# Hybrid layer: latent-attention heads and a gated state-space branch, merged by projection

A Trainium2 kernel in raw Bass, and a series of changes to it. Each change is traced through the code, then its result is given.

The kernel normalises and transposes the input, then projects it in groups of 256 columns through a four-slot weight ring that the sync queue fills, Activation rounds to a high part and Pool splits into a low part. The tensor engine accumulates each group in PSUM with three matmuls per tile, and Activation evacuates the first twelve groups through `ev` to DRAM scratch. The state-space branch works in 4 batches of 8 pairs of channel groups: weights in `cw` are transposed into `mats`, multiplied with `u2` into `states`, scanned on the vector engine, and turned into outputs by a Toeplitz product. Latent attention over 8 heads, a gated linear unit and an output projection follow. The engines are ordered only by hand-placed semaphores, most of which count completed instructions or DMAs of one kind.

## The inputs

The reference program's inputs, by name, type and shape:

~~~text
x: float32 [1, 512, 2048]
positions: int32 [1, 512]
norm_pre: float32 [1, 2048]
norm_post: float32 [1, 2048]
w_in: float32 [1, 2048, 3904]
q_norm: float32 [1, 512]
w_uq: float32 [1, 512, 1536]
kv_norm: float32 [1, 256]
w_ukv: float32 [1, 256, 2048]
ssm_a_re: float32 [1, 64, 64]
ssm_a_im: float32 [1, 64, 64]
ssm_b_re: float32 [1, 64, 64, 16]
ssm_b_im: float32 [1, 64, 64, 16]
ssm_c_re: float32 [1, 64, 16, 64]
ssm_c_im: float32 [1, 64, 16, 64]
ssm_d: float32 [1, 1024]
ssm_log_step: float32 [1, 64]
w_glu: float32 [1, 1024, 2048]
w_out: float32 [1, 2048, 2048]
~~~

## The kernel

This version passes the check below. Parts that the changes do not touch are left out, as marked.

~~~python
from contextlib import ExitStack
import concourse.bass as bass
from concourse import mybir
F32 = mybir.dt.float32
F32R = mybir.dt.float32r
I32 = mybir.dt.int32
ALU = mybir.AluOpType
ACT = mybir.ActivationFunctionType
AX = mybir.AxisListType
P = 128
SEQ = 512
D = 2048
HEADS = 8
NOPE = 128
ROPE = 64
QR = 512
KVR = 256
CH = 1024
GC = 16
STATES = 64
PAIRS = CH // GC // 2
L = 8
NQ = SEQ // L
KT = D // P
TT = SEQ // P
EPS = 1e-6
SCALE = 1.0 / float(NOPE + ROPE) ** 0.5
TWO_PI = 6.283185307179586
PI_A, PI_B, PI_C = 6.28125, 0.0019350051879882812, 3.0199159819e-07
ROUND = 12582912.0
PI_SAFE = 3.1415925
HALF_PI = 1.5707963267948966
COL_CKV = QR
COL_KR = QR + KVR
COL_GM = COL_KR + ROPE
COL_U = COL_GM + CH
COL_GS = COL_U + CH
UNIT = 1024
RING = 4
GRP = 256
BATCH = 8
NB = PAIRS // BATCH
PADK = (L - 1) * GC + P
N_U, N_GM, N_GS, N_CQ, N_CKV, N_KR = 0, 4, 8, 12, 14, 15
W_KR = 4 * N_KR
W_KN = W_KR + 1
W_V = W_KN + 2
W_Q = W_V + 2
W_ROPE = W_Q + 4
W_GLU = W_ROPE + 2
W_OUT = W_GLU + 16
W_END = W_OUT + 32
C_ID, C_MASK, C_FREQ, C_SIGN, C_COLS = 0, P, 2 * P, 2 * P + 1, 2 * P + 2
(R_ARE, R_AIM, R_STEP, R_ZR, R_ZI, R_ER, R_TH, R_V, R_N, R_R, R_M, R_S, R_C, R_S2, R_NR, R_NI, R_X, R_Y,
 R_DEN, R_FR, R_FI) = range(21)
def hybrid_layer(nc, a, out):
    ctx = ExitStack()
    with ctx:
        def sb(name, shape, dt=F32, scope=ctx):
            return scope.enter_context(nc.sbuf_tensor(name, shape, dt))
        def sem(name):
            return ctx.enter_context(nc.semaphore(name))
        u_dram = nc.dram_tensor("u_scratch", [CH, SEQ], F32, kind="Internal").ap()
        gm_dram = nc.dram_tensor("gate_mla_scratch", [CH, SEQ], F32, kind="Internal").ap()
        gs_dram = nc.dram_tensor("gate_ssm_scratch", [CH, SEQ], F32, kind="Internal").ap()
        y_dram = nc.dram_tensor("y_scratch", [CH, SEQ], F32, kind="Internal").ap()
        taps_dram = nc.dram_tensor("taps_scratch", [2 * GC, PAIRS, PADK], F32, kind="Internal").ap()
# ... lines 68 to 141 left out
        part3.close()
        og = sb("og", [P, TT, D], F32, part2)
        xr = sb("xr", [P, TT, D], F32, part2)
        g_post = sb("g_post", [P, D], F32, part2)
        part2.close()
        ps = ctx.enter_context(nc.psum_tensor("ps", [P, 8, 512], F32))
        class Sems:
            pass
        S = Sems()
        NAMES = """consts_in g_pre_in prm_in bc_in pos_in hi_done lo_done w_used const_done x_sq x_rms x_rinv
            x_normed xT_done xhi_done xlo_done prm_links prmT_done ls_ready step_done z_ready z_acts angle_ready
            trig_done rope_angle rope_trig ctT_done b_done proj_done proj_evac ev_done ev_stored cwr_step cwi_step
            bxT_done bx_ready u2_in vin_done vin_evac scan_step bd_done taps_done taps_step taps_ready taps_stored
            zero_stored toep_in y_done y_ready y_stored lat_sq lat_sum lat_ssq lat_rms lat_link lat_normed
            lat_hi_done lat_lo_done kr_evac kr_link kr_done head_done head_evac rope_mul rope_done yhi_done ylo_done
            glu_done sig_done glu_val glu_prod ghi_done glo_done s_done s_link s_max exp_done den_done p_done
            pT_done pT_evac o_done o_gated ohi_done olo_done out_done out_sq og_done fin_sum fin_root fin_inv
            fin_done xr_in g_post_in out_stored"""
        for name in NAMES.split():
            S.__dict__[name] = sem(name)
        x_in = [sem(f"x_in{t}") for t in range(TT)]
        w_in = [sem(f"w_in{s}") for s in range(RING)]
        yraw_in = [sem(f"yraw_in{s}") for s in range(2)]
        gs_in = [sem(f"gs_in{s}") for s in range(2)]
        gm_in = [sem(f"gm_in{s}") for s in range(2)]
        block = ctx.enter_context(nc.Block())
        def unit_in(w, col):
            u = w % 4
            return a["w_in"][u * 512:(u + 1) * 512, bass.ds(col, GRP)].rearrange("(k p) n -> p k n", p=P)
        def pieces(w):
            return 1 if w < W_KN or w >= W_OUT else 4 if W_ROPE <= w < W_GLU else 2
        def loaded(w):
            return 16 * sum(pieces(x) for x in range(w % RING, w + 1, RING))
        def tiles_of(w):
            return 4 if w < W_Q else 2
        def used(w):
            if W_KN <= w < W_GLU:
                return S.head_done, sum(tiles_of(x) for x in range(W_KN, w + 1))
            return S.w_used, w + 1 - (W_GLU - W_KN if w >= W_GLU else 0)
        def load(sp, slot, src, turn, first=False):
            if not first:
                sp.wait_ge(S.lo_done, 4 * turn + (slot - 3))
            sp.dma_start(stage[:, slot, :].rearrange("p (k n) -> p k n", k=src.shape[1]), src
                         ).then_inc(w_in[slot], 16)
        def split_hi(act, slot, turn):
            act.wait_ge(w_in[slot], 16 * turn + 16)
            act.wait_ge(S.w_used, 4 * turn + (slot - 3))
            round_unit(act, slot)
        def split_hi_at(act, w):
            act.wait_ge(w_in[w % RING], loaded(w))
            if w >= RING:
                act.wait_ge(*used(w - RING))
            round_unit(act, w % RING)
        def round_unit(act, slot):
            act.activation(w_hi[:, slot, :], stage[:, slot, :], ACT.Copy).then_inc(S.hi_done, 1)
        def split_lo(pool, slot, turn):
            pool.wait_ge(S.hi_done, 4 * turn + (slot + 1))
            pool.tensor_tensor(w_lo[:, slot, :], stage[:, slot, :], w_hi[:, slot, :].bitcast(F32),
                               ALU.subtract).then_inc(S.lo_done, 1)
        def split_lo_at(pool, w):
            split_lo(pool, w % RING, w // RING)
        def three(pe, o, s_hi, s_lo, m_hi, m_lo, start, stop):
            pe.matmul(o, s_hi, m_hi, start=start, stop=False)
            pe.matmul(o, s_hi, m_lo, start=False, stop=False)
            return pe.matmul(o, s_lo, m_hi, start=False, stop=stop)
        def x_rows(ap, t, jj):
            return ap.rearrange("(q j) d -> j q d", j=L)[2 * t + jj]
        def natural(ap):
            return ap.rearrange("p (q j) -> p j q", j=L)
        def steps(ap):
            return ap.rearrange("p (j q) -> p j q", j=L)
# ... lines 213 to 215 left out
        def _(sp):
            def load_x(t):
                for jj in range(2):
                    sp.dma_start(xt[64 * jj:64 * jj + 64, t, :], x_rows(a["x"], t, jj)).then_inc(x_in[t], 16)
            def load_w(w, col):
                load(sp, w % 4, unit_in(w, col), w // 4, first=w < 4)
# ... lines 222 to 229 left out
            sp.dma_start(araw[:, 1, :], a["ssm_a_im"].rearrange("(g h) n -> g (h n)", h=2)).then_inc(S.prm_in, 16)
            sp.dma_start(lsraw[:, :], a["ssm_log_step"].rearrange("a (g h) -> (a g) h", h=2)).then_inc(S.prm_in, 16)
            sp.dma_start(draw[:, :], a["ssm_d"].rearrange("a (g c) -> (a g) c", c=2 * GC)).then_inc(S.prm_in, 16)
            for i, (g, n) in enumerate((("q_norm", 4), ("kv_norm", 2))):
                sp.dma_start(g_lat[:, 4 * i:4 * i + n], a[g].rearrange("a (k p) -> p (a k)", p=P)).then_inc(S.prm_in, 16)
            sp.wait_ge(S.xT_done, 16)
            for i, n in enumerate(("ssm_b_re", "ssm_b_im")):
                sp.dma_start(braw[:, i], a[n].rearrange("(g h) n c -> (h n) g c", h=2)).then_inc(S.bc_in, 16)
            for i, n in enumerate(("ssm_c_re", "ssm_c_im")):
                sp.dma_start(craw[:, i], a[n].rearrange("(b g) c n -> (g c) b n", b=BATCH)).then_inc(S.bc_in, 16)
            sp.dma_start(pos[:, :], a["positions"].to_broadcast([P, SEQ])).then_inc(S.pos_in, 16)
            for w in range(4, 8):
                load_w(w, COL_U + GRP)
            def load_u2(b):
                for r in range(L):
                    src = u_dram[bass.ds(b * (2 * BATCH * GC), 2 * BATCH * GC), (L - 1 - r) * NQ:(L - r) * NQ]
                    sp.dma_start(u2[GC * r:GC * r + GC], src.rearrange("(g c) q -> c g q", c=GC)).then_inc(S.u2_in, 16)
            with sp.Fori(0, 2) as i:
                for par in range(2):
                    for u in range(4):
                        col = (COL_GM - COL_U - 2 * GRP) * i + (COL_U + 2 * GRP + par * GRP)
                        load(sp, u, unit_in(u, col), 2 * i + (2 + par))
            sp.wait_ge(S.ev_stored, 16 * 4)
            with sp.Fori(0, 2) as i:
                for par in range(2):
                    sp.wait_ge(S.vin_evac, 4 * i + (2 * par + 1))
                    load_u2(2 * i + par)
                    for u in range(4):
                        col = (COL_GS - COL_GM - 2 * GRP) * i + (COL_GM + 2 * GRP + par * GRP)
                        load(sp, u, unit_in(u, col), 2 * i + (6 + par))
            sp.wait_ge(S.vin_done, NB)
            load_u2(0)
            sp.dma_start(taps_dram[:, :, 0:PADK - P],
                         zeros[:, :].unsqueeze(1).to_broadcast([2 * GC, PAIRS, PADK - P])).then_inc(S.zero_stored, 16)
            with sp.Fori(0, 2) as i:
                for par in range(2):
# ... lines 266 to 268 left out
            def load_toeplitz(b):
                sp.wait_ge(S.taps_ready, 2 * b + 2)
                sp.dma_start(taps_dram[:, b * BATCH:(b + 1) * BATCH, PADK - P:PADK], taps).then_inc(S.taps_stored, 16)
                sp.wait_ge(S.taps_stored, 16 * b + 16)
                if b == 0:
                    sp.wait_ge(S.zero_stored, 16)
                if b == 0:
                    sp.wait_ge(S.vin_done, NB)
                else:
                    sp.wait_ge(S.y_done, b)
                dst = mats[:, :, :].rearrange("p (g h) n -> p h g n", h=2)
                for r in range(L):
# ... lines 281 to 312 left out
            def load_gs(m):
                sp.wait_ge(S.glu_prod, m - 1) if m >= 2 else None
                sp.dma_start(lat[:, 4 + m % 2], gs_dram[P * m:P * m + P]).then_inc(gs_in[m % 2], 16)
            def load_gm(h):
                if h < 2:
                    sp.wait_ge(S.glu_prod, 7 + h)
                else:
                    sp.wait_ge(S.o_gated, h - 1)
                sp.dma_start(lat[:, 4 + h % 2], gm_dram[P * h:P * h + P]).then_inc(gm_in[h % 2], 16)
# ... lines 322 to 352 left out
        def _(act):
            def x_tile(t):
                for k in range(4):
                    act.wait_ge(S.xT_done, 4 * t + k + 1)
                    act.activation(h_hi[:, 4 * k:4 * k + 4, P * t:P * t + P],
                                   ps[:, 4 * ((t + 1) % 2) + k].rearrange("p (k n) -> p k n", k=4),
                                   ACT.Copy).then_inc(S.xhi_done, 1)
            act.wait_ge(S.const_done, 2)
            for t in range(TT):
                act.wait_ge(x_in[t], 32)
                if t:
                    act.wait_ge(S.x_sq, t)
                act.activation(junk[:, :], xt[:, t, :], ACT.Square, accum_out=small[:, 0, t:t + 1]).then_inc(S.x_sq, 1)
                act.wait_ge(S.x_sq, t + 1)
                act.activation(small[:, 1, t:t + 1], small[:, 0, t:t + 1], ACT.Sqrt, bias=eps[:, :],
                               scale=1.0 / D).then_inc(S.x_rms, 1)
                if t:
                    x_tile(t - 1)
                    split_hi_at(act, t - 1)
            x_tile(TT - 1)
            split_hi_at(act, 3)
            act.wait_ge(S.ls_ready, 2)
            act.activation(prm[:, R_STEP], prm[:, R_STEP], ACT.Exp).then_inc(S.step_done, 1)
            act.wait_ge(S.z_ready, 2)
            act.activation(prm[:, R_ER], prm[:, R_ZR], ACT.Exp).then_inc(S.z_acts, 1)
            act.activation(prm[:, R_TH], prm[:, R_ZR], ACT.Tanh, scale=0.5).then_inc(S.z_acts, 1)
            act.wait_ge(S.angle_ready, 1)
            act.activation(prm[:, R_S], prm[:, R_R], ACT.Sin).then_inc(S.trig_done, 1)
            act.activation(prm[:, R_C], prm[:, R_M], ACT.Sin).then_inc(S.trig_done, 1)
            act.wait_ge(S.rope_angle, 1)
            act.activation(sin[:, :], ang[:, 2], ACT.Sin).then_inc(S.rope_trig, 1)
            act.activation(cos[:, :], ang[:, 3], ACT.Sin).then_inc(S.rope_trig, 1)
            def evacuate(n, par, func, dram, row):
                act.wait_ge(S.w_used, 4 * n + 4)
                for m in range(2):
                    act.activation(ev[:, m], ps[:, 2 * par + m], func).then_inc(S.proj_evac, 1)
                act.wait_ge(S.proj_evac, 2 * n + 2)
                act.dma_start(dram[bass.ds(row, GRP)].rearrange("(m p) n -> p m n", p=P), ev[:, :, :]
                              ).then_inc(S.ev_stored, 16)
                act.wait_ge(S.ev_stored, 16 * n + 16)
            for n0, func, dram in ((N_U, ACT.Copy, u_dram), (N_GM, ACT.Silu, gm_dram), (N_GS, ACT.Silu, gs_dram)):
                with act.Fori(0, 2) as i:
                    for par in range(2):
                        for u in range(4):
                            split_hi(act, u, 2 * i + (n0 + par + 1))
                        evacuate(2 * i + (n0 + par), par, func, dram, (2 * GRP) * i + par * GRP)
            def gelu(b):
                act.wait_ge(S.y_done, b + 1)
                if b:
                    act.wait_ge(S.y_stored, 16 * L * b)
                for m in range(2):
                    act.activation(yb[:, :, :].rearrange("p (g h) q -> p h g q", h=2)[:, m],
                                   ps[:, 6 + m].rearrange("p (g q) -> p g q", q=NQ),
                                   ACT.Gelu_apprx_tanh).then_inc(S.y_ready, 1)
                act.wait_ge(S.y_ready, 2 * b + 2)
                dst = y_dram[2 * BATCH * GC * b:2 * BATCH * GC * (b + 1)].rearrange("(g c) (j q) -> j c g q", c=GC, j=L)
                for j in range(L):
                    act.dma_start(dst[j], yb[GC * j:GC * j + GC]).then_inc(S.y_stored, 16)
            def latent(n, first, consumed):
                act.wait_ge(S.w_used, 4 * n + 4)
                act.wait_ge(*consumed)
                for m in range(2):
                    bank = ps[:, 2 * (n % 2) + m]
                    act.activation(natural(ev[:, m]), steps(bank), ACT.Square).then_inc(S.lat_sq, 1)
                    act.activation(natural(lat[:, first + m]), steps(bank), ACT.Copy).then_inc(S.proj_evac, 1)
# ... lines 418 to 437 left out
            def head_tile(j):
                act.wait_ge(S.head_done, j + 1)
                i = j % 8
                src = ps[:, j % 4]
                if j < 8:
                    act.activation(kn[:, i], src, ACT.Copy).then_inc(S.head_evac, 1)
                elif j < 16:
                    act.activation(vv[:, i % 4, 512 * (i // 4):512 * (i // 4) + 512], src, ACT.Copy
                                   ).then_inc(S.head_evac, 1)
                else:
                    act.activation(qn[:, i], src, ACT.Copy, scale=SCALE).then_inc(S.head_evac, 1)
# ... lines 449 to 455 left out
            def y_tile(k):
                act.wait_ge(yraw_in[0 if k > 3 else 1], 16)
                act.activation(y_hi[:, k], yraw[:, k], ACT.Copy).then_inc(S.yhi_done, 1)
# ... lines 459 to 465 left out
            def glu(m):
                for w in (W_GLU + 4 + 2 * m, W_GLU + 5 + 2 * m):
                    split_hi_at(act, w)
                act.wait_ge(*used(W_GLU + 2 * m + 1))
                if m:
                    act.wait_ge(S.glu_val, m)
                act.activation(glu_t[:, 0], ps[:, 2 * (m % 2) + 1], ACT.Sigmoid).then_inc(S.sig_done, 1)
                act.wait_ge(S.glu_prod, m + 1)
                act.activation(mixed_hi[:, 8 + m], glu_t[:, 1], ACT.Copy).then_inc(S.ghi_done, 1)
            for m in range(8):
                glu(m)
            def softmax_exp(h, i):
                n = P * (i + 1)
                act.wait_ge(S.s_max, 4 * h + i + 1)
                if h:
                    act.wait_ge(S.pT_done, 4 * (h - 1) + i + 1)
                act.activation(lat[:, i, 0:n], ps[:, i, 0:n], ACT.Exp, bias=soft[:, 0, i:i + 1],
                               accum_out=soft[:, 1, i:i + 1]).then_inc(S.exp_done, 1)
            def transposed(h, i):
                act.wait_ge(S.pT_done, 4 * h + i + 1)
                if h >= 2:
                    act.wait_ge(S.o_done, h - 1)
                act.activation(pt[:, h % 2, 0:i + 1, P * i:P * i + P],
                               ps[:, 4 + i % 2, 0:P * (i + 1)].rearrange("p (k n) -> p k n", n=P),
                               ACT.Copy).then_inc(S.pT_evac, 1)
            def gated(h):
                act.wait_ge(S.o_gated, h + 1)
                act.activation(mixed_hi[:, h], glu_t[:, h % 2], ACT.Copy).then_inc(S.ohi_done, 1)
# ... lines 494 to 501 left out
            def out_squares(c):
                act.wait_ge(*used(W_OUT + 8 * c + 7))
                for t in range(TT):
                    if 4 * c + t:
                        act.wait_ge(S.out_sq, 4 * c + t)
                    act.activation(glu_t[:, 0], ps[:, 4 * (c % 2) + t], ACT.Square, accum_out=fin[:, t, c:c + 1]
                                   ).then_inc(S.out_sq, 1)
# ... lines 509 to 516 left out
        def weights_view(x, b, ri, n):
            v = x[:, 0:n, ri, bass.ds(b * BATCH, BATCH)].rearrange("p k g -> p g k")
            return v.unsqueeze(3).to_broadcast([P, BATCH, n, GC])
        def table_view(x, b, ri, n):
            return x[:, ri, bass.ds(b * BATCH, BATCH)].unsqueeze(2).to_broadcast([P, BATCH, n, GC])
        def weights_real(v, table, b, n, count):
            v.tensor_tensor(cw[:, :, 0, 0:n], weights_view(powers, b, 0, n), table_view(table, b, 0, n),
                            ALU.mult).then_inc(S.cwr_step, 1)
            v.tensor_tensor(tmp[:, 0, :, 0:n], weights_view(powers, b, 1, n), table_view(table, b, 1, n),
                            ALU.mult).then_inc(S.cwr_step, 1)
            v.wait_ge(S.cwr_step, count + 2)
            v.tensor_tensor(cw[:, :, 0, 0:n], cw[:, :, 0, 0:n], tmp[:, 0, :, 0:n], ALU.subtract
                            ).then_inc(S.cwr_step, 1)
        def weights_imag(pool, table, b, n, count, sign):
            pool.tensor_tensor(cw[:, :, 1, 0:n], weights_view(powers, b, 1 if sign > 0 else 2, n),
                               table_view(table, b, 0, n), ALU.mult).then_inc(S.cwi_step, 1)
            pool.tensor_tensor(tmp[:, 1, :, 0:n], weights_view(powers, b, 0, n), table_view(table, b, 1, n),
                               ALU.mult).then_inc(S.cwi_step, 1)
            pool.wait_ge(S.cwi_step, count + 2)
            pool.tensor_tensor(cw[:, :, 1, 0:n], cw[:, :, 1, 0:n], tmp[:, 1, :, 0:n],
                               ALU.add if sign > 0 else ALU.subtract).then_inc(S.cwi_step, 1)
        @block.gpsimd
        def _(pool):
            for w in range(4):
                split_lo(pool, w, 0)
            with pool.Fori(0, 2) as i:
                for par in range(2):
                    for u in range(4):
                        split_lo(pool, u, 2 * i + (par + 1))
            pool.wait_ge(S.b_done, 1)
            with pool.Fori(0, 2) as i:
                for par in range(2):
                    weights_imag(pool, bbar, 2 * i + par, L, 6 * i + 3 * par, 1)
                    for u in range(4):
                        split_lo(pool, u, 2 * i + (N_GM + par + 1))
                    pool.wait_ge(S.bxT_done, 8 * i + (4 * par + 4))
            weights_imag(pool, ct, 0, L + 1, 3 * NB, -1)
            with pool.Fori(0, 2) as i:
                for par in range(2):
                    for u in range(4):
                        split_lo(pool, u, 2 * i + (N_GS + par + 1))
            def add(o, x, y):
                pool.tensor_tensor(o, x, y, ALU.add).then_inc(S.lat_sum, 1)
            for n in (12, 13, 14):
                b = n - 11
                for w in (4 * n + 4, 4 * n + 5):
                    split_lo_at(pool, w)
                pool.wait_ge(S.y_done, b)
                weights_imag(pool, ct, b, L + 1, 3 * (NB + b), -1)
                for w in (4 * n + 6, 4 * n + 7):
                    split_lo_at(pool, w)
                pool.wait_ge(S.lat_sq, 2 * (n - 11))
                if n == 12:
                    add(k_rot[:, :], ev[:, 0], ev[:, 1])
                elif n == 13:
                    pool.wait_ge(S.lat_sum, 1)
                    add(k_rot[:, :], k_rot[:, :], ev[:, 0])
                    pool.wait_ge(S.lat_sum, 2)
                    add(k_rot[:, :], k_rot[:, :], ev[:, 1])
                else:
# ... lines 577 to 597 left out
        def _(v):
            v.memset(ones[:, :], 1.0).then_inc(S.const_done, 1)
            v.memset(eps[:, :], EPS).then_inc(S.const_done, 1)
            def x_remainder(t):
                for k in range(4):
                    v.wait_ge(S.xhi_done, 4 * t + k + 1)
                    o = (slice(None), slice(4 * k, 4 * k + 4), slice(P * t, P * t + P))
                    v.tensor_tensor(h_lo[o], ps[:, 4 * ((t + 1) % 2) + k].rearrange("p (k n) -> p k n", k=4),
                                    h_hi[o].bitcast(F32), ALU.subtract).then_inc(S.xlo_done, 1)
# ... lines 607 to 620 left out
            def link(ins):
                links[0] += 1
                ins.then_inc(S.prm_links, 1)
                v.wait_ge(S.prm_links, links[0])
            def angle(x, n, r, m, last):
                link(v.tensor_scalar(n, x, 1.0 / TWO_PI, ROUND, ALU.mult, ALU.add))
                link(v.tensor_scalar(n, n, ROUND, None, ALU.subtract))
                link(v.scalar_tensor_tensor(r, n, -PI_A, x, ALU.mult, ALU.add))
                link(v.scalar_tensor_tensor(r, n, -PI_B, r, ALU.mult, ALU.add))
                link(v.scalar_tensor_tensor(r, n, -PI_C, r, ALU.mult, ALU.add))
                link(v.tensor_scalar(r, r, PI_SAFE, -PI_SAFE, ALU.min, ALU.max))
                link(v.scalar_tensor_tensor(m, r, -1.0, r, ALU.mult, ALU.max))
                v.tensor_scalar(m, m, -1.0, HALF_PI, ALU.mult, ALU.add).then_inc(last, 1)
            def R(i):
                return prm[:, i]
            def tt(o, x, y, op):
                link(v.tensor_tensor(o, x, y, op))
# ... lines 638 to 692 left out
            link(v.tensor_copy(chunk_a[:, 1, 0], powers[:, L, 1]))
            v.wait_ge(S.bc_in, 64)
            fr = R(R_FR).unsqueeze(2).to_broadcast([P, PAIRS, GC])
            fi = R(R_FI).unsqueeze(2).to_broadcast([P, PAIRS, GC])
# ... lines 697 to 701 left out
            tt(t0, braw[:, 0], fi, ALU.mult)
            v.tensor_tensor(bbar[:, 1], bbar[:, 1], t0, ALU.add).then_inc(S.b_done, 1)
            v.wait_ge(S.b_done, 1)
            v.wait_ge(S.ctT_done, 1)
            for ri in range(2):
                v.tensor_copy(ct[:, ri].rearrange("p g c -> p (g c)"), ps[:, 5 + ri]).then_inc(S.b_done, 1)
            v.wait_ge(S.b_done, 3)
            tt(same_ch[:, :], ident[0:2 * GC, 0:GC], ident[0:2 * GC, GC:2 * GC], ALU.add)
            link(v.memset(zeros[:, :], 0.0))
            v.wait_ge(S.rope_trig, 2)
            v.memset(states[:, 0], 0.0).then_inc(S.vin_evac, 1)
            with v.Fori(0, 2) as i:
                for par in range(2):
                    b = 2 * i + par
                    weights_real(v, bbar, b, L, 6 * i + 3 * par)
                    for k in range(4):
                        v.wait_ge(S.bxT_done, 8 * i + (4 * par + k + 1))
                        v.tensor_copy(mats[:, 4 * k:4 * k + 4].rearrange("p g n -> p (g n)"), ps[:, 4 + k]
                                      ).then_inc(S.bx_ready, 1)
                    v.wait_ge(S.vin_done, 2 * i + (par + 1))
                    for m in range(2):
                        v.tensor_copy(
                            states[:, 1:NQ + 1, :, bass.ds(b * BATCH + 4 * m, 4)].rearrange("p q r g -> p g r q"),
                            ps[:, 4 + m].rearrange("p (g r q) -> p g r q", g=4, r=2)).then_inc(S.vin_evac, 1)
            def block_diagonal(b):
                if b:
                    v.wait_ge(S.taps_done, b)
                for h in range(2):
                    v.tensor_copy(bd[64 * h:64 * h + 64, :, :, GC * h:GC * h + GC],
                                     bbar[64 * h:64 * h + 64, :, b * BATCH:(b + 1) * BATCH].rearrange(
                                         "p r g c -> p g r c")).then_inc(S.bd_done, 1)
            v.memset(bd[:, :, :, :], 0.0).then_inc(S.bd_done, 1)
            v.wait_ge(S.bd_done, 1)
            block_diagonal(0)
            v.wait_ge(S.bxT_done, 4 * NB)
            weights_real(v, ct, 0, L + 1, 3 * NB)
            v.wait_ge(S.vin_evac, 2 * NB + 1)
            with v.Fori(0, NQ - 2) as i:
                v.tensor_tensor(sw[:, :, :, :], chunk_a[:, :, :, :],
                                states[:, bass.ds(i + 1, 1)].to_broadcast([P, 2, 2, PAIRS]), ALU.mult
                                ).then_inc(S.scan_step, 1)
                v.wait_ge(S.scan_step, 3 * i + 1)
                v.tensor_tensor(st[:, :, :], sw[:, :, 0], sw[:, :, 1], ALU.add).then_inc(S.scan_step, 1)
                v.wait_ge(S.scan_step, 3 * i + 2)
                nxt = states[:, bass.ds(i + 2, 1)].rearrange("p a r g -> p (a r) g")
                v.tensor_tensor(nxt, nxt, st[:, :, :], ALU.add).then_inc(S.scan_step, 1)
                v.wait_ge(S.scan_step, 3 * i + 3)
            def taps_of(b):
                v.tensor_tensor(dm[:, :, :], same_ch[:, :].unsqueeze(1).to_broadcast([2 * GC, BATCH, GC]),
                                dsk[:, b * BATCH:(b + 1) * BATCH].unsqueeze(2).to_broadcast([2 * GC, BATCH, GC]),
                                ALU.mult).then_inc(S.taps_step, 1)
                v.wait_ge(S.taps_step, b + 1)
                v.wait_ge(S.taps_done, b + 1)
                src = ps[0:2 * GC, 4:6].rearrange("p b (g n) -> p (b g) n", g=4)
                v.tensor_copy(taps[:, :, GC:P], src[:, :, GC:P]).then_inc(S.taps_ready, 1)
                v.tensor_tensor(taps[:, :, 0:GC], src[:, :, 0:GC], dm[:, :, :], ALU.add).then_inc(S.taps_ready, 1)
            def output_weights(b):
                v.wait_ge(S.y_done, b)
                v.wait_ge(S.taps_stored, 16 * b)
                weights_real(v, ct, b, L + 1, 3 * (NB + b))
                block_diagonal(b)
            def normalise(tiles, rms, root):
                v.wait_ge(S.lat_rms, root)
                v.reciprocal(rms, rms).then_inc(S.lat_link, 1)
                v.wait_ge(S.lat_link, root)
                for k in tiles:
                    v.scalar_tensor_tensor(lat[:, k], lat[:, k], g_lat[:, k:k + 1], rms, ALU.mult, ALU.mult
                                           ).then_inc(S.lat_normed, 1)
            taps_of(0)
            for b in (1, 2):
# ... lines 772 to 777 left out
            for i, k in enumerate((4, 5, 0, 1, 2, 3)):
                v.wait_ge(S.lat_hi_done, i + 1)
                v.tensor_tensor(lat_lo[:, k], lat[:, k], lat_hi[:, k].bitcast(F32), ALU.subtract
                                ).then_inc(S.lat_lo_done, 1)
                if i == 1:
                    for to, of, n, m in ((0, 0, 64, 0), (64, 0, 64, 0), (0, 32, 32, 1), (32, 0, 32, 1),
                                         (64, 32, 32, 1), (96, 0, 32, 1)):
                        v.tensor_copy(natural(ev[to:to + n, m]), steps(ps[of:of + n, 2])).then_inc(S.kr_evac, 1)
            v.wait_ge(S.kr_evac, 6)
            v.tensor_tensor(ev[:, 0], ev[:, 0], cos[:, :], ALU.mult).then_inc(S.kr_link, 1)
            v.scalar_tensor_tensor(ev[:, 1], ev[:, 1], rope_sign, sin[:, :], ALU.mult, ALU.mult
                                   ).then_inc(S.kr_link, 1)
            v.wait_ge(S.kr_link, 2)
            v.tensor_tensor(k_rot[:, :], ev[:, 0], ev[:, 1], ALU.add).then_inc(S.kr_done, 1)
            for quad in range(2):
                v.wait_ge(S.head_done, 27 + quad)
                if quad:
                    v.wait_ge(S.rope_done, 8)
                for k, (bank, table) in enumerate(((4, cos), (6, sin), (6, cos), (4, sin))):
                    v.scalar_tensor_tensor(lat[:, k], ps[:, bank + quad], SCALE, table[:, :], ALU.mult, ALU.mult
                                           ).then_inc(S.rope_mul, 1)
                v.wait_ge(S.rope_mul, 4 * quad + 4)
                for hq in range(4):
                    h = 4 * quad + hq
                    rows = slice(32 * hq, 32 * hq + 32)
                    to = 64 * (h % 2)
                    v.tensor_tensor(qr[to:to + 32, h // 2], lat[rows, 0], lat[rows, 1], ALU.subtract
                                    ).then_inc(S.rope_done, 1)
                    v.tensor_tensor(qr[to + 32:to + 64, h // 2], lat[rows, 2], lat[rows, 3], ALU.add
                                    ).then_inc(S.rope_done, 1)
            def glu(m, par, turn):
                v.wait_ge(S.sig_done, m + 1)
                v.tensor_tensor(glu_t[:, 1], ps[:, 2 * par], glu_t[:, 0], ALU.mult).then_inc(S.glu_val, 1)
                v.wait_ge(S.glu_val, m + 1)
                v.wait_ge(gs_in[par], 16 * turn + 16)
                v.tensor_tensor(glu_t[:, 1], glu_t[:, 1], lat[:, 4 + par], ALU.mult).then_inc(S.glu_prod, 1)
                v.wait_ge(S.ghi_done, m + 1)
                v.wait_ge(S.glo_done, m + 1)
            with v.Fori(0, 4) as i:
                for par in range(2):
                    glu(2 * i + par, par, i)
            def row_max(h, i):
                n = P * (i + 1)
                diag = ps[:, i, P * i:n]
                v.wait_ge(S.s_done, 4 * h + i + 1)
                v.tensor_tensor(diag, diag, mask, ALU.add).then_inc(S.s_link, 1)
                v.wait_ge(S.s_link, 4 * h + i + 1)
                if h:
                    v.wait_ge(S.exp_done, 4 * (h - 1) + i + 1)
                v.tensor_reduce(soft[:, 0, i:i + 1], ps[:, i, 0:n], AX.X, ALU.max, negate=True).then_inc(S.s_max, 1)
            def normalised(h, i):
                v.wait_ge(S.exp_done, 4 * h + i + 1)
                v.reciprocal(soft[:, 2, i:i + 1], soft[:, 1, i:i + 1]).then_inc(S.den_done, 1)
                v.wait_ge(S.den_done, 4 * h + i + 1)
                v.tensor_scalar(lat[:, i, 0:P * (i + 1)], lat[:, i, 0:P * (i + 1)], soft[:, 2, i:i + 1], None,
                                ALU.mult).then_inc(S.p_done, 1)
            def gate(h):
                v.wait_ge(S.o_done, h + 1)
                v.wait_ge(gm_in[h % 2], 16 * (h // 2) + 16)
                if h >= 2:
                    v.wait_ge(S.ohi_done, h - 1)
                    v.wait_ge(S.olo_done, h - 1)
                v.tensor_tensor(steps(glu_t[:, h % 2]), natural(ps[:, 6 + h % 2]), steps(lat[:, 4 + h % 2]), ALU.mult
                                ).then_inc(S.o_gated, 1)
            for h in range(HEADS + 1):
                if h < HEADS:
                    for i in range(TT):
                        row_max(h, i)
                        if i:
                            normalised(h, i - 1)
                    normalised(h, TT - 1)
                if h:
                    gate(h - 1)
            v.wait_ge(S.g_post_in, 16)
            for c in range(4):
                for t in range(TT):
                    v.wait_ge(S.out_sq, 4 * c + t + 1)
                    v.tensor_tensor(og[:, t, 512 * c:512 * c + 512], ps[:, 4 * (c % 2) + t],
                                    g_post[:, 512 * c:512 * c + 512], ALU.mult).then_inc(S.og_done, 1)
            for t in range(TT):
                v.tensor_reduce(fin[:, t, 4:5], fin[:, t, 0:4], AX.X, ALU.add).then_inc(S.fin_sum, 1)
            v.wait_ge(S.xr_in, 16 * 2 * TT)
            v.wait_ge(S.og_done, 16)
            for t in range(TT):
                v.wait_ge(S.fin_root, t + 1)
                v.reciprocal(fin[:, t, 6:7], fin[:, t, 5:6]).then_inc(S.fin_inv, 1)
                v.wait_ge(S.fin_inv, t + 1)
                v.scalar_tensor_tensor(og[:, t, :], og[:, t, :], fin[:, t, 6:7], xr[:, t, :], ALU.mult, ALU.add
                                       ).then_inc(S.fin_done, 1)
        @block.tensor
        def _(pe):
# ... lines 869 to 885 left out
            def group(n, par, between=None, first=False):
                if not first:
                    pe.wait_ge(S.proj_evac, 2 * n - 2)
                for u in range(4):
                    pe.wait_ge(S.lo_done, 4 * n + u + 1)
                    for k in range(4):
                        for m in range(2):
                            cols = slice(GRP * k + P * m, GRP * k + P * m + P)
                            mm = three(pe, ps[:, 2 * par + m], w_hi[:, u, cols], w_lo[:, u, cols],
                                       h_hi[:, 4 * u + k], h_lo[:, 4 * u + k], u == 0 and k == 0, u == 3 and k == 3)
                    mm.then_inc(S.w_used, 1)
                    if u == 1 and between:
                        between()
            for n in range(4):
                group(n, n % 2, first=n < 2)
                if n == 0:
                    pe.wait_ge(S.bc_in, 64)
                    pe.wait_ge(S.ls_ready, 2)
                    for ri in range(2):
                        for blk in range(BATCH):
                            for h in range(2):
                                m = pe.matmul(ps[64 * h:64 * h + 64, 5 + ri, 64 * blk:64 * blk + 64],
                                              craw[:, ri, blk],
                                              ident.rearrange("p (g h c) -> p h g c", h=2, c=GC)[:, h],
                                              start=True, stop=True)
                    m.then_inc(S.ctT_done, 1)
            def transpose_inputs(b, first):
                pe.wait_ge(S.cwr_step, 3 * b + 3)
                pe.wait_ge(S.cwi_step, 3 * b + 3)
                pe.wait_ge(S.vin_evac, 2 * b + 1)
                pe.wait_ge(S.b_done, 3)
                for k in range(16):
                    m = pe.transpose(ps[:, 4 + k // 4, P * (k % 4):P * (k % 4) + P],
                                     cw[:, k // 2, k % 2, 0:L].rearrange("p k c -> p (k c)"), ident)
                    if k % 4 == 3:
                        m.then_inc(S.bxT_done, 1)
            def chunk_inputs(b):
                pe.wait_ge(S.bx_ready, 4 * b + 4)
                pe.wait_ge(S.u2_in, 16 * L * b + 16 * L)
                for k in range(16):
                    for h in range(2):
                        m = pe.matmul(ps[64 * h:64 * h + 64, 4 + k // 8, NQ * (k % 8):NQ * (k % 8) + NQ],
                                      mats[:, k, 64 * h:64 * h + 64], u2[:, 2 * (k // 2) + h], start=True, stop=True)
                m.then_inc(S.vin_done, 1)
            with pe.Fori(0, 2) as i:
                for par in range(2):
                    b = 2 * i + par
                    group(2 * i + (N_GM + par), par, lambda: transpose_inputs(b, False))
                    chunk_inputs(b)
            with pe.Fori(0, 2) as i:
                for par in range(2):
                    group(2 * i + (N_GS + par), par)
            def taps_mm(b):
                pe.wait_ge(S.cwr_step, 3 * (NB + b) + 3)
                pe.wait_ge(S.cwi_step, 3 * (NB + b) + 3)
                pe.wait_ge(S.bd_done, 2 * b + 3)
                if b == 0:
                    pe.wait_ge(S.vin_evac, 2 * NB + 1)
                else:
                    pe.wait_ge(S.taps_ready, 2 * b)
                if b == 3:
                    pe.wait_ge(S.lat_rms, 1)
                for g in range(BATCH):
                    for ri in range(2):
                        m = pe.matmul(ps[0:2 * GC, 4 + g // 4, P * (g % 4):P * (g % 4) + P], bd[:, g, ri],
                                      cw[:, g, ri, 0:L].rearrange("p k c -> p (k c)"), start=ri == 0, stop=ri == 1)
                m.then_inc(S.taps_done, 1)
            def outputs(b):
                pe.wait_ge(S.toep_in, 256 * b + 256)
                pe.wait_ge(S.u2_in, 16 * L * (NB + b + 1))
                if b == 0:
                    pe.wait_ge(S.scan_step, 3 * (NQ - 2))
                else:
                    pe.wait_ge(S.y_ready, 2 * b)
                for h in range(2):
                    for pair in range(BATCH):
# ... lines 962 to 975 left out
            def latent_squares(i):
                pe.wait_ge(S.lat_sum, 3 + i)
                pe.wait_ge(S.taps_ready, 6 + 2 * i)
                pe.matmul(ps[:, 4 + i], ones[:, :], ev[:, 0] if i else k_rot[:, :], start=True, stop=True
                          ).then_inc(S.lat_ssq, 1)
# ... lines 981 to 1063 left out
            def scores(h):
                half = slice(64 * (h % 2), 64 * (h % 2) + 64)
                for i in range(TT):
                    n = P * (i + 1)
                    q = slice(P * i, n)
                    if h:
                        pe.wait_ge(S.exp_done, 4 * (h - 1) + i + 1)
                    pe.matmul(ps[:, i, 0:n], qn[:, h, q], kn[:, h, 0:n], start=True, stop=False)
                    pe.matmul(ps[:, i, 0:n], qr[half, h // 2, q], k_rot[half, 0:n], start=False, stop=True
                              ).then_inc(S.s_done, 1)
# ... lines 1074 to 1122 left out
_INS = ['x', 'positions', 'norm_pre', 'norm_post', 'w_in', 'q_norm', 'w_uq', 'kv_norm', 'w_ukv', 'ssm_a_re',
        'ssm_a_im', 'ssm_b_re', 'ssm_b_im', 'ssm_c_re', 'ssm_c_im', 'ssm_d', 'ssm_log_step', 'w_glu', 'w_out']
_MATRICES = ('x', 'w_in', 'w_uq', 'w_ukv', 'ssm_a_re', 'ssm_a_im', 'ssm_b_re', 'ssm_b_im', 'ssm_c_re', 'ssm_c_im',
             'w_glu', 'w_out')
def _constants():
    import numpy as np
    c = np.zeros((P, C_COLS), np.float32)
    c[:, C_ID:C_ID + P] = np.eye(P)
    c[:, C_MASK:C_MASK + P] = np.where(np.tri(P, dtype=bool), 0.0, -3e38)
    r = np.arange(P)
    c[:, C_FREQ] = (np.float32(10000.0) ** (-np.arange(0, ROPE, 2, dtype=np.float32) / np.float32(ROPE)))[r % 32]
    c[:, C_SIGN] = np.where(r // 32 % 2, 1.0, -1.0)
    return c
def kernel(**inputs):
# ... lines 1137 to 1148 left out
    for key, v in arrays.items():
        aps[key[3:-5]] = nc.dram_tensor(key, v.shape, _mybir.dt.from_np(v.dtype), kind="ExternalInput").ap()
    out = nc.dram_tensor("out_0_dram", (SEQ, D), F32, kind="ExternalOutput").ap()
# ... lines 1152 to 1155 left out
~~~

## The check

Each version is built for the chip and then run in the instruction-level simulator with its race detector on. The run must end, and the outputs must be finite and agree with the reference within bounds. A version can fail by a data race (a PSUM bank conflict among them), a semaphore race, a deadlock, NaN or inf, wrong values, a read of memory that it has not written, or a refusal by the build. The simulator fills memory that was never written with NaN and refuses most reads of bytes that still belong to an earlier tile.

## Change 1, to the kernel above

~~~diff
--- before.py
+++ after.py
@@ -546,6 +546,7 @@
             pool.wait_ge(S.b_done, 1)
             with pool.Fori(0, 2) as i:
                 for par in range(2):
+                    pool.wait_ge(S.bxT_done, 8 * i + 4 * par)
                     weights_imag(pool, bbar, 2 * i + par, L, 6 * i + 3 * par, 1)
                     for u in range(4):
                         split_lo(pool, u, 2 * i + (N_GM + par + 1))
@@ -713,12 +714,14 @@
             with v.Fori(0, 2) as i:
                 for par in range(2):
                     b = 2 * i + par
+                    v.wait_ge(S.bxT_done, 8 * i + 4 * par)
                     weights_real(v, bbar, b, L, 6 * i + 3 * par)
+                    v.wait_ge(S.vin_done, b)
                     for k in range(4):
                         v.wait_ge(S.bxT_done, 8 * i + (4 * par + k + 1))
                         v.tensor_copy(mats[:, 4 * k:4 * k + 4].rearrange("p g n -> p (g n)"), ps[:, 4 + k]
                                       ).then_inc(S.bx_ready, 1)
-                    v.wait_ge(S.vin_done, 2 * i + (par + 1))
+                    v.wait_ge(S.vin_done, b + 1)
                     for m in range(2):
                         v.tensor_copy(
                             states[:, 1:NQ + 1, :, bass.ds(b * BATCH + 4 * m, 4)].rearrange("p q r g -> p g r q"),
@@ -735,7 +738,7 @@
             block_diagonal(0)
             v.wait_ge(S.bxT_done, 4 * NB)
             weights_real(v, ct, 0, L + 1, 3 * NB)
-            v.wait_ge(S.vin_evac, 2 * NB + 1)
+            v.wait_ge(S.vin_evac, 2 * NB)
             with v.Fori(0, NQ - 2) as i:
                 v.tensor_tensor(sw[:, :, :, :], chunk_a[:, :, :, :],
                                 states[:, bass.ds(i + 1, 1)].to_broadcast([P, 2, 2, PAIRS]), ALU.mult
@@ -807,12 +810,12 @@
                                     ).then_inc(S.rope_done, 1)
             def glu(m, par, turn):
                 v.wait_ge(S.sig_done, m + 1)
+                v.wait_ge(S.ghi_done, m)
+                v.wait_ge(S.glo_done, m)
                 v.tensor_tensor(glu_t[:, 1], ps[:, 2 * par], glu_t[:, 0], ALU.mult).then_inc(S.glu_val, 1)
                 v.wait_ge(S.glu_val, m + 1)
                 v.wait_ge(gs_in[par], 16 * turn + 16)
                 v.tensor_tensor(glu_t[:, 1], glu_t[:, 1], lat[:, 4 + par], ALU.mult).then_inc(S.glu_prod, 1)
-                v.wait_ge(S.ghi_done, m + 1)
-                v.wait_ge(S.glo_done, m + 1)
             with v.Fori(0, 4) as i:
                 for par in range(2):
                     glu(2 * i + par, par, i)
@@ -839,6 +842,8 @@
                     v.wait_ge(S.olo_done, h - 1)
                 v.tensor_tensor(steps(glu_t[:, h % 2]), natural(ps[:, 6 + h % 2]), steps(lat[:, 4 + h % 2]), ALU.mult
                                 ).then_inc(S.o_gated, 1)
+            v.wait_ge(S.ghi_done, 8)
+            v.wait_ge(S.glo_done, 8)
             for h in range(HEADS + 1):
                 if h < HEADS:
                     for i in range(TT):
~~~

The change adds waits on bxT_done and vin_done around the weight and mats writes, lowers the vector engine's vin_evac wait before the scan to 2 * NB, and moves the ghi_done and glo_done waits in glu. Two things are to be checked: whether every copy into states has landed before the scan reads it, and whether glu_t[:, 1] is rewritten only after its earlier readers finish.

`vin_evac` rises once for the memset of `states[:, 0]` and twice in each of 4 batches, 9 in all. `v.wait_ge(S.vin_evac, 2 * NB)` asks for 8 and leaves out the ninth, the copy of pairs 28 to 31, while the first scan instruction reads `states[:, 1]`, which that copy writes. Both sit on the vector engine. Between them run the `bd` memset, the two copies of `block_diagonal(0)` and three instructions of `weights_real`, with waits for `bd_done` 1 and `cwr_step` 14 that these later instructions satisfy. Both waits count increments that later Vector instructions make on completion, and these cover the earlier copy, so the copy has landed.

In `glu`, the old waits for `m + 1` closed call m; the new waits for `m` open call m. Call m + 1 therefore still needs m + 1 on both counters before it writes `glu_t[:, 1]`. After call 7, `v.wait_ge(S.ghi_done, 8)` and `v.wait_ge(S.glo_done, 8)` precede `gate(1)`, the next writer. The added batch waits ask for 4b and b, which the preceding batch already supplied.

Verdict: it passes the check.

Result: the version passed the check.

## Change 2, on top of change 1

This one passes the check and is taken as given; a later change starts from it.

~~~diff
--- before.py
+++ after.py
@@ -252,7 +252,7 @@
             sp.wait_ge(S.ev_stored, 16 * 4)
             with sp.Fori(0, 2) as i:
                 for par in range(2):
-                    sp.wait_ge(S.vin_evac, 4 * i + (2 * par + 1))
+                    sp.wait_ge(S.vin_done, 2 * i + par)
                     load_u2(2 * i + par)
                     for u in range(4):
                         col = (COL_GS - COL_GM - 2 * GRP) * i + (COL_GM + 2 * GRP + par * GRP)
@@ -550,7 +550,7 @@
                     weights_imag(pool, bbar, 2 * i + par, L, 6 * i + 3 * par, 1)
                     for u in range(4):
                         split_lo(pool, u, 2 * i + (N_GM + par + 1))
-                    pool.wait_ge(S.bxT_done, 8 * i + (4 * par + 4))
+            pool.wait_ge(S.bxT_done, 4 * NB)
             weights_imag(pool, ct, 0, L + 1, 3 * NB, -1)
             with pool.Fori(0, 2) as i:
                 for par in range(2):
@@ -710,7 +710,7 @@
             tt(same_ch[:, :], ident[0:2 * GC, 0:GC], ident[0:2 * GC, GC:2 * GC], ALU.add)
             link(v.memset(zeros[:, :], 0.0))
             v.wait_ge(S.rope_trig, 2)
-            v.memset(states[:, 0], 0.0).then_inc(S.vin_evac, 1)
+            link(v.memset(states[:, 0], 0.0))
             with v.Fori(0, 2) as i:
                 for par in range(2):
                     b = 2 * i + par
@@ -917,7 +917,8 @@
             def transpose_inputs(b, first):
                 pe.wait_ge(S.cwr_step, 3 * b + 3)
                 pe.wait_ge(S.cwi_step, 3 * b + 3)
-                pe.wait_ge(S.vin_evac, 2 * b + 1)
+                pe.wait_ge(S.vin_evac, 2 * b)
+                pe.wait_ge(S.bx_ready, 4 * b)
                 pe.wait_ge(S.b_done, 3)
                 for k in range(16):
                     m = pe.transpose(ps[:, 4 + k // 4, P * (k % 4):P * (k % 4) + P],
@@ -945,7 +946,7 @@
                 pe.wait_ge(S.cwi_step, 3 * (NB + b) + 3)
                 pe.wait_ge(S.bd_done, 2 * b + 3)
                 if b == 0:
-                    pe.wait_ge(S.vin_evac, 2 * NB + 1)
+                    pe.wait_ge(S.vin_evac, 2 * NB)
                 else:
                     pe.wait_ge(S.taps_ready, 2 * b)
                 if b == 3:
~~~

## Change 3, to the kernel above

~~~diff
--- before.py
+++ after.py
@@ -759,7 +759,6 @@
                 v.wait_ge(S.y_done, b)
                 v.wait_ge(S.taps_stored, 16 * b)
                 weights_real(v, ct, b, L + 1, 3 * (NB + b))
-                block_diagonal(b)
             def normalise(tiles, rms, root):
                 v.wait_ge(S.lat_rms, root)
                 v.reciprocal(rms, rms).then_inc(S.lat_link, 1)
@@ -807,6 +806,8 @@
                                     ).then_inc(S.rope_done, 1)
             def glu(m, par, turn):
                 v.wait_ge(S.sig_done, m + 1)
+                v.wait_ge(S.ghi_done, m)
+                v.wait_ge(S.glo_done, m)
                 v.tensor_tensor(glu_t[:, 1], ps[:, 2 * par], glu_t[:, 0], ALU.mult).then_inc(S.glu_val, 1)
                 v.wait_ge(S.glu_val, m + 1)
                 v.wait_ge(gs_in[par], 16 * turn + 16)
~~~

The change removes the block_diagonal call from output_weights and adds waits on ghi_done and glo_done at the start of the vector engine's glu. Two things are to be checked: whether bd holds batch b and bd_done reaches 2 * b + 3 for every taps_mm(b), and whether the counts m on ghi_done and glo_done are reached before that glu call must proceed.

`bd_done` rises once for `v.memset(bd[:, :, :, :], 0.0)` and twice for `block_diagonal(0)`, which gives 3. The removed call in `output_weights` was the printed line that added two more for each later batch. `taps_mm(b)` waits for `2 * b + 3`: 3 at b = 0, which is met, and 5 at b = 1. The two waits before it are satisfied, since five earlier weight sets and the one of batch 1 give `cwr_step` and `cwi_step` 18. The tensor engine then stops at `pe.wait_ge(S.bd_done, 2 * b + 3)` with 3 against 5. `taps_of(1)` needs `taps_done` 2, which only that blocked `taps_mm(1)` raises, so the vector engine parks too and can add nothing.

A second fault lies behind it: `bd` would still hold batch 0 of `bbar`, so later taps would be wrong. The wait comes before those matmuls, so it is met first.

In `glu`, the preceding call already ended by waiting for `ghi_done` and `glo_done` at m, and m = 0 asks for nothing. Those added waits block nobody, but the vector engine never arrives there.

Verdict: it deadlocks.

Result: the version deadlocked.

~~~text
DeadlockException: Deadlock detected!
simulate(): machine quiescent with 15 timeline(s) still parked — deadlock:
  The program has branches, so an instruction said to be still to come may never run.
  Core 0: PE is stuck at I-4504 (EventSemaphore, just before kernel.py:951): bd_done (Sem140) is 3 and must be >= 5. Everything found on this core that adds to it has run; DVE I-2575 (TensorCopy, kernel.py:730) is t
~~~

## Change 4, on top of change 2

~~~diff
--- before.py
+++ after.py
@@ -252,7 +252,7 @@
             sp.wait_ge(S.ev_stored, 16 * 4)
             with sp.Fori(0, 2) as i:
                 for par in range(2):
-                    sp.wait_ge(S.vin_done, 2 * i + par)
+                    sp.wait_ge(S.vin_evac, 4 * i + (2 * par + 1))
                     load_u2(2 * i + par)
                     for u in range(4):
                         col = (COL_GS - COL_GM - 2 * GRP) * i + (COL_GM + 2 * GRP + par * GRP)
@@ -384,12 +384,12 @@
             act.activation(cos[:, :], ang[:, 3], ACT.Sin).then_inc(S.rope_trig, 1)
             def evacuate(n, par, func, dram, row):
                 act.wait_ge(S.w_used, 4 * n + 4)
+                act.wait_ge(S.ev_stored, 16 * n)
                 for m in range(2):
                     act.activation(ev[:, m], ps[:, 2 * par + m], func).then_inc(S.proj_evac, 1)
                 act.wait_ge(S.proj_evac, 2 * n + 2)
                 act.dma_start(dram[bass.ds(row, GRP)].rearrange("(m p) n -> p m n", p=P), ev[:, :, :]
                               ).then_inc(S.ev_stored, 16)
-                act.wait_ge(S.ev_stored, 16 * n + 16)
             for n0, func, dram in ((N_U, ACT.Copy, u_dram), (N_GM, ACT.Silu, gm_dram), (N_GS, ACT.Silu, gs_dram)):
                 with act.Fori(0, 2) as i:
                     for par in range(2):
~~~

The change makes the sync queue wait on vin_evac instead of vin_done before load_u2 and moves the ev_stored wait in evacuate ahead of the writes to ev. Two things are to be checked: whether vin_evac can reach 4 * i + (2 * par + 1) before that load_u2 has run, and whether the last store from ev finishes before latent writes ev.

In the version it starts from, the memset of `states[:, 0]` goes through `link` and raises `prm_links`. `vin_evac` therefore rises only at the two copies into `states` per batch. At i = 0 and par = 0 the sync queue now asks for `4 * i + (2 * par + 1)`, which is 1, before `load_u2(0)`. The first such copy stands behind `v.wait_ge(S.vin_done, b + 1)`, which is 1. `vin_done` is raised at the end of `chunk_inputs(0)`, which first waits for `u2_in` 128. `u2_in` gets those 128 from the eight DMAs of `load_u2(0)`, 16 each, which the sync queue has not issued. Sync waits for vector, vector for tensor, and tensor for sync, with `vin_evac`, `vin_done` and `u2_in` all at 0.

`evacuate(n)` asks for `16 * n`, which the n earlier stores supply, so Activation passes it up to n = 4. It then parks on `w_in[0]` for turn 6, a load that follows `load_u2(0)` on the sync queue. `latent(12)` needs `w_used` 52, and the tensor engine stopped after five groups at 20, so its write of `ev` is never reached.

Verdict: it deadlocks.

Result: the version deadlocked.

~~~text
DeadlockException: Deadlock detected!
simulate(): machine quiescent with 41 timeline(s) still parked — deadlock:
  core 0 I-1932: parked on SemWait { wait: SyncWait { sync_type: semaphore, id: 105, ant_name: Some("hi_done"), wait_mode: sem_ge_reg, wait_value: None, wait_reg: Some("Pool_tmp_1929") }, receive_overhead_ns: 35 }
  core 0 I-1934: parked on DeviceAcquire { device: Engine { engine: Pool, component: WAIT_STAGE }, role: OTHER, parts: DeviceParts { mask: 65535, mode: 0 } }
  core 0 I-3819: parked on DeviceAcquire { device: Engine { engine: PE, component: WAIT_STAGE }, role: OTHER, parts: DeviceParts { mask: 65535, mode: 0 } }
  core 0 I-3819: parked on SemWait { wait: SyncWait { sync_type: semaphore, id: 136, ant_name: Some("u2_in"), wait_mode: sem_ge_reg, wait_value: None, wait_reg: Some("PE_tmp_3816") }, receive_overhead_ns: 29 }
[cut]
~~~
